# A change to a kernel

A Trainium2 kernel in Tile. Each change is traced through the code before it is run; then its result is given, and at the end why.

## The inputs

From the reference program:

~~~python
D_MODEL = 1024
BATCH = 1
SEQ = 256
DEPTH = 1
HG_HEADS = 4
HG_HEAD_K = 128
HG_HEAD_V = 128
HG_KEY = HG_HEADS * HG_HEAD_K
HG_VAL = HG_HEADS * HG_HEAD_V
GLA_HEADS = 4
GLA_HEAD_K = 64
GLA_HEAD_V = 128
GLA_KEY = GLA_HEADS * GLA_HEAD_K
GLA_VAL = GLA_HEADS * GLA_HEAD_V
GLA_GATE_RANK = 16
GLA_GATE_NORMALIZER = 16.0
MIX_WIDTH = HG_VAL + GLA_VAL
IN_SPLITS = (HG_KEY, HG_KEY, HG_VAL, HG_VAL, GLA_KEY, GLA_KEY, GLA_VAL, GLA_GATE_RANK, GLA_VAL)
IN_WIDTH = sum(IN_SPLITS)
CHUNK = 64
PEER_HEADS = 8
PEER_N_KEYS = 128
PEER_N_EXPERTS = PEER_N_KEYS * PEER_N_KEYS
PEER_QUERY_DIM = 256
PEER_HALF = PEER_QUERY_DIM // 2
PEER_TOPK = 16
PEER_BLOCK = 128
EPS = 1e-6
N_BRANCH = 4
BRANCH_W = D_MODEL // 2
DN_HEADS = 4
DN_DK = BRANCH_W // DN_HEADS
DN_DV = BRANCH_W // DN_HEADS
DN_CHUNK = 64
CONV_W = 4
GM_GROUPS = 4
GM_CH = BRANCH_W // GM_GROUPS
GM_CHUNK = 128
SW_HEADS = 8
SW_KV_HEADS = 2
SW_HD = BRANCH_W // SW_HEADS
SW_WINDOW = 128
SW_BLOCK = 128
MEM_LEN = 256
def setup_inputs(seed=0):
    out = dict(first_inputs(seed))
    for name, value in second_inputs(seed + 1).items():
        if name != "x":
            out[name + "_2"] = value
    return out
def setup_inputs(seed=0):
    import zlib
    import numpy as np
    out = dict(_drawn_inputs(seed))
    spreads = {}
    factors = {'hg_lower_logits': 4.292,
     'hg_norm_g': 3.03,
     'gla_norm_g': 2.877,
     'norm_mem_2': 6.334,
     'sinks_2': 120.897,
     'dn_norm_2': 4.532,
     'gm_norm_2': 8.0,
     'spatial_b_2': 5.462,
     'norm2_g': 2.878}
    for name, (base, spread) in spreads.items():
        noise = np.random.default_rng([zlib.crc32(name.encode()), seed]).standard_normal(out[name].shape)
        drawn = base * np.exp(spread * noise) if base else spread * noise
        out[name] = __import__('jax').numpy.asarray(drawn.astype(out[name].dtype))
    for name, factor in factors.items():
        out[name] = (out[name] * factor).astype(out[name].dtype)
    return out
~~~

## The kernel

This version passes the check below. Parts that the changes do not touch are left out, as marked.

~~~python
from contextlib import ExitStack
import numpy as np
import concourse.bass as bass
import concourse.tile as tile
from concourse import mybir
from concourse._compat import with_exitstack
F32 = mybir.dt.float32
F32R = mybir.dt.float32r
BF = mybir.dt.bfloat16
I32 = mybir.dt.int32
U32 = mybir.dt.uint32
AF = mybir.ActivationFunctionType
OP = mybir.AluOpType
AX = mybir.AxisListType
PSUM = bass.MemoryType.PSUM
P = 128
T = 256
NB = T // P
D = 1024
# ... lines 20 to 28 stand in the diff
LEVELS = (1, 2, 4, 8, 16, 32, 64)
C_N1, C_NP, C_NM, C_BG, C_HG, C_CW, C_SB = 0, 8, 16, 24, 26, 34, 82
C_END = 86
R_HN, R_GN, R_DN, R_AL, R_DT, R_SK = 0, 128, 256, 384, 388, 392
R_END = R_GM = 400
M_ID, M_TRI, M_LOW, M_UP = 0, 1, 2, 3
(G_IN, G_V, G_G, G_OUT, G_Q, G_V2, G_MEM, G_QKV, G_SWQ, G_XMQ, Z_GU, Z_GV, G_AGAIN, Z_GZ, Z_SW, Z_XM, Z_DN, G_GATE,
 G_O2, G_END) = (0, 3, 5, 7, 9, 10, 15, 17, 20, 21, 22, 23, 24, 29, 30, 31, 32, 33, 45, 47)
AGAIN = G_AGAIN - G_QKV
STREAM = (*range(10), 3, 4, *range(10, 22), *range(15, 20), *range(22, 40))
SPLIT = ((G_IN, G_Q), (Z_GU, G_AGAIN), (Z_GZ, G_END))
UP_B, UP_C, UP_M, UP_A = 0, 1, 2, 3
def run(*gens):
    live = list(gens)
    while live:
        for g in list(live):
            try:
                next(g)
            except StopIteration:
                live.remove(g)
def weave(main, fill, rate):
    due, more, i = 0.0, True, 0
    for waits in main:
        if waits is True:
            next(fill)
            yield
            continue
        due += rate(i) if callable(rate) else rate
        i += 1
        while more and due >= 1.0:
            due -= 1.0
            try:
                next(fill)
            except StopIteration:
                more = False
        yield
    yield from fill
def pace(main, step, fills, gap):
    now, wake = 0.0, {f: 0.0 for f in fills}
    def go(f):
        try:
            r = next(f)
# ... lines 71 to 83 left out
def until(d, *keys):
    for _ in range(10000):
        if all(k in d for k in keys):
            return
        yield True
    raise KeyError(keys)
def chain(*gens):
    for g in gens:
        yield from g
@with_exitstack
def kernel_body(ctx, tc, I, out, dbg=None):
    nc = tc.nc
    dbg = dbg or {}
# ... lines 97 to 102 stand in the diff
    def slot(name, dt=F32):
# ... lines 104 to 109 stand in the diff
    raw, parts = {}, {}
    state = {"next": 0, "cut": 0, "depth": 8, "ahead": 8, "share": 2}
    def is_split(i):
        return any(4 * a <= i < 4 * b for a, b in SPLIT)
    def chunks(t):
        return t.rearrange("p (c n) -> p c n", c=2)
    def load_to(n, queue=nc.sync):
        while state["next"] < min(n, 4 * G_END):
            i = state["next"]
            raw[i] = slot(f"w{i}")
            queue.dma_start(out=raw[i], in_=I["wts"][4 * STREAM[i // 4] + i % 4])
            state["next"] += 1
    def cut(x, hi, lo, eng=None):
        S.copy(hi, x)
        (eng or V).tensor_tensor(out=lo, in0=x, in1=hi.bitcast(F32), op=OP.subtract)
# ... lines 125 to 131 stand in the diff
    def wt(g, c):
        i = 4 * g + c // 2
        load_to(i + 1 + state["depth"])
        cut_to(i + 1 + state["ahead"])
        return chunks(raw[i])[:, c % 2]
    def wt2(g, c):
        wt(g, c)
        return [p[:, c % 2] for p in parts[4 * g + c // 2]]
    xv = I["x"].rearrange("o (b p) d -> p (o b) d", p=P)
    xr = [slot(f"x{b}") for b in range(NB)]
    mats = cpool.tile([P, 4, P], F32, name="mats")
    ident, tri, low, up = [mats[:, i] for i in range(4)]
    chan = cpool.tile([P, C_END], F32, name="chan")
    lvl = cpool.tile([P, 7, P], F32, name="lvl")
    w_low = slot("w_low")
    w_glow, w_gup = w_low[:, :KC * 16].rearrange("p (c n) -> p c n", c=KC), w_low[:16, 512:768]
    rows = cpool.tile([P, R_END], F32, name="rows")
    nc.sync.dma_start(out=xr[0], in_=xv[:, 0])
    nc.sync.dma_start(out=mats, in_=I["mats"])
    nc.sync.dma_start(out=xr[1], in_=xv[:, 1])
    nc.sync.dma_start(out=chan, in_=I["chan"])
    load_to(4)
    nc.sync.dma_start(out=w_glow, in_=I["w_glow"].rearrange("p (c n) -> p c n", c=KC))
    nc.sync.dma_start(out=w_gup, in_=I["gla_w_gate_up"][0])
    load_to(6)
    nc.sync.dma_start(out=rows, in_=I["rows"][:, :R_END].to_broadcast([P, R_END]))
    load_to(8)
    nc.sync.dma_start(out=lvl, in_=I["lvl"])
    def row(i, name, queue=S):
        t = slot(name)
        queue.dma_start(out=t, in_=I["gains"][i:i + 1].to_broadcast([P, D]))
# ... lines 163 to 170 left out
    G.iota(iota16, pattern=[[1, 16]], base=0, channel_multiplier=0, allow_small_or_imprecise_dtypes=True)
    def bank(name, tag="pj"):
        return psum.tile([P, 512], F32, tag=tag, name=name)
    def bank4(name, tag="ps"):
        return bank(name, tag).rearrange("p (a b) -> p a b", b=P)
    def small(name, *shape, dt=F32, bufs=2):
        return work.tile([P, *shape], dt, tag=name, name=name, bufs=bufs)
    def rstd(ss, n, scale, name, eps=EPS):
        t = small(f"rsa{n}", n)
        V.tensor_scalar(t, ss, scale, eps, op0=OP.mult, op1=OP.add)
# ... lines 181 to 185 left out
        V.tensor_single_scalar(ri, t.bitcast(I32), 1, op=OP.logical_shift_right)
        V.tensor_scalar(ri, ri, -1.0, float(0x5F3759DF), op0=OP.mult, op1=OP.add)
        for _ in range(3):
# ... lines 189 to 201 left out
        G.tensor_tensor(out=t[:, 1:2], in0=t[:, 0:1], in1=mhalf, op=OP.pow)
# ... lines 203 to 205 left out
        for nh in range(2):
# ... lines 207 to 212 left out
    def transposed(x, put, n=KC, scale=None):
        for h in range(n // 4):
            pt = bank4("pt")
            for c in range(4):
                cc = 4 * h + c
                if scale is None:
                    TE.transpose(pt[:, c], x[:, cc * P:(cc + 1) * P], ident)
                else:
                    TE.matmul(pt[:, c], x[:, cc * P:(cc + 1) * P], scale, start=True, stop=True)
            yield
            put(h, pt)
        yield
    def put_into(dst):
        def put(h, pt):
            o = dst[:, 4 * h:4 * h + 4]
            if h % 2:
                V.tensor_copy(o, pt)
            else:
                S.copy(o, pt)
        return put
    def gained(o, pt, gain, h):
        V.tensor_tensor(out=o, in0=pt, in1=gain[:, 4 * h:4 * h + 4, None].to_broadcast([P, 4, P]), op=OP.mult)
    def mm3(ps, first, second, start, stop):
        (fh, fl), (sh, sl) = first, second
        TE.matmul(ps, fh, sh, start=start, stop=False)
        TE.matmul(ps, fh, sl, start=False, stop=False)
        TE.matmul(ps, fl, sh, start=False, stop=stop)
    def proj_tok(g, xT, name, n=KC, c0=0, w0=0):
        ps = bank(name)
        for c in range(n):
            x = xT(c0 + c)
            if isinstance(x, tuple):
                mm3(ps, x, wt2(g, w0 + c), c == 0, c == n - 1)
            else:
                TE.matmul(ps, x, wt(g, w0 + c), start=c == 0, stop=c == n - 1)
            if c % 2:
                yield
        return ps
    def proj_chan(ps, g, cb, xT):
        s = slice(cb * P, (cb + 1) * P)
        for c in range(KC):
            x = xT(c)
            if isinstance(x, tuple):
                mm3(ps, [w[:, s] for w in wt2(g, c)], x, c == 0, c == KC - 1)
            else:
                TE.matmul(ps, wt(g, c)[:, s], x, start=c == 0, stop=c == KC - 1)
    def scaled(x, name):
        xs = slot(f"{name}_s")
        r = row_rstd(x, D, name, xs)
        V.tensor_scalar(xs, x, r, None, op0=OP.mult)
        return xs
    xT = [slot3(f"xT{b}", 8) for b in range(NB)]
    xh = [slot3(f"xh{i}", 4, T, F32R) for i in range(2)]
    xl = [slot3(f"xl{i}", 4, T, F32R) for i in range(2)]
    def norm1(b):
        tb = slice(b * P, (b + 1) * P)
        def put(h, pt):
            t = xT[b][:, 4 * h:4 * h + 4]
            if b == 0:
                gained(t, pt, chan[:, C_N1:C_N1 + 8], h)
            else:
                for c in range(4):
                    S.activation(t[:, c], pt[:, c], AF.Copy, scale=chan[:, C_N1 + 4 * h + c:C_N1 + 4 * h + c + 1])
            cut(t, xh[h][:, :, tb], xl[h][:, :, tb])
        xs = scaled(xr[b], f"n1{b}")
        yield
        yield from transposed(xs, put)
    def xT_all(c):
        return xh[c // 4][:, c % 4], xl[c // 4][:, c % 4]
    def xT_of(b):
        def f(c):
            return tuple(t[c // 4][:, c % 4, b * P:(b + 1) * P] for t in (xh, xl))
        return f
# ... lines 286 to 288 left out
    gls_ = slot3("gls", 2 * KC, 16, F32R)
    gls = gls_[:, :KC], gls_[:, KC:]
    def bounds():
        V.tensor_tensor(out=lb[:, 0], in0=l0, in1=l1, op=OP.max)
        V.tensor_tensor(out=lb[:, 1], in0=l0, in1=lb[:, 0], op=OP.subtract)
        V.tensor_tensor(out=lb[:, 2], in0=l1, in1=lb[:, 0], op=OP.subtract)
        S.activation(lb[:, 1:3], lb[:, 1:3], AF.Exp)
        V.tensor_tensor(out=lb[:, 3], in0=lb[:, 1], in1=lb[:, 2], op=OP.add)
        V.reciprocal(lb[:, 4], lb[:, 3])
        V.tensor_tensor(out=fb, in0=lb[:, 2], in1=lb[:, 4], op=OP.mult)
        V.tensor_scalar(fb, fb, 0.5, None, op0=OP.mult)
        V.tensor_tensor(out=fa, in0=lb[:, 1], in1=lb[:, 4], op=OP.mult)
        V.tensor_tensor(out=fa, in0=fa, in1=fb, op=OP.add)
        V.tensor_scalar(nfb, fb, -1.0, None, op0=OP.mult)
        cut(w_glow, gls[0], gls[1])
    q1 = [slot3(f"q1{b}", 6) for b in range(NB)]
    k1 = [slot3(f"k1{b}", 6) for b in range(NB)]
    f1 = [slot3(f"f1{b}", 6) for b in range(NB)]
    v1 = [slot3(f"v1{b}", 8) for b in range(NB)]
    og = [slot3(f"og{b}", 8) for b in range(NB)]
    def chan_pair(g, hh, name):
        ps = bank(name)
        for j in range(2):
            proj_chan(ps[:, j * T:(j + 1) * T], g, 2 * hh + j, xT_all)
        return ps
    def by_block(ap, b):
        return ap.rearrange("p (j b t) -> p j b t", j=2, b=NB)[:, :, b]
    def front_chan():
        two = psum.tile([P, 2, 512], F32, tag="acc", bufs=1, name="hf")
        pss = [bank("hf"), bank("hf"), two[:, 0], two[:, 1]]
        for c in range(KC):
            for cb in range(4):
                mm3(pss[cb][:, :T], [w[:, cb * P:(cb + 1) * P] for w in wt2(G_IN, c)], xT_all(c), c == 0, c == KC - 1)
        for h in range(4):
            th = small("th", 512)[:, :T]
            S.activation(th, pss[h][:, :T], AF.Tanh, scale=0.5)
            for b in range(NB):
                t = th[:, b * P:(b + 1) * P]
                V.tensor_scalar(f1[b][:, h], t, fb[:, h:h + 1], fa[:, h:h + 1], op0=OP.mult, op1=OP.add)
                V.tensor_scalar(k1[b][:, h], t, nfb[:, h:h + 1], fb[:, h:h + 1], op0=OP.mult, op1=OP.add)
        yield
        state["ahead"] = 8
        ps = bank("glow")
        for c in range(KC):
            mm3(ps[:16, :T], [w[:, c] for w in gls], xT_all(c), c == 0, c == KC - 1)
        glow = slot("glow")[:16, :T]
        V.tensor_copy(glow, ps[:16, :T])
        for hh in range(2):
            ps = chan_pair(G_IN + 1, hh, "hq")
            th = small("th", 512)
            S.activation(th, ps, AF.Tanh, scale=0.5)
            ph = slot("ph")[:, :512]
            S.activation(ph, ps, AF.Copy, scale=0.5)
            for b in range(NB):
                V.scalar_tensor_tensor(q1[b][:, 2 * hh:2 * hh + 2], by_block(th, b), 1.0, by_block(ph, b),
                                       op0=OP.add, op1=OP.mult)
            if hh == 0:
                pz = bank("gz")
                for j in range(2):
                    TE.matmul(pz[:, j * T:(j + 1) * T], w_gup[:, j * P:(j + 1) * P], glow, start=True, stop=True)
                za, zm = small("th", 512), slot("zm")[:, :512]
                for j in range(2):
                    bg = chan[:, C_BG + j:C_BG + j + 1]
                    s = slice(j * T, (j + 1) * T)
                    S.activation(za[:, s], pz[:, s], AF.Abs, bias=bg)
                    V.tensor_scalar(zm[:, s], pz[:, s], bg, 0.0, op0=OP.add, op1=OP.min)
                S.activation(za, za, AF.Exp, scale=-1.0)
                S.activation(za, za, AF.Ln, bias=one)
                V.tensor_tensor(out=zm, in0=zm, in1=za, op=OP.subtract)
                for b in range(NB):
                    S.activation(f1[b][:, 4:6], by_block(zm, b), AF.Exp, scale=1.0 / 16.0)
            yield
        ps = chan_pair(G_IN + 2, 0, "gq")
        for b in range(NB):
            S.activation(q1[b][:, 4:6], by_block(ps, b), AF.Copy, scale=64.0 ** -0.5)
        yield
        ps = chan_pair(G_IN + 2, 1, "gk")
        for b in range(NB):
            S.copy(k1[b][:, 4:6], by_block(ps, b))
        yield
    def gate_tok(dst, ps, gain):
        th = small("th", 512)
        S.activation(th, ps, AF.Tanh, scale=0.5)
        V.scalar_tensor_tensor(th, th, 1.0, ps, op0=OP.add, op1=OP.mult)
        V.tensor_tensor(out=dst, in0=th.rearrange("p (h d) -> p h d", h=4),
                        in1=gain[:, None, :].to_broadcast([P, 4, P]), op=OP.mult)
    def front_v(b):
        for half in range(2):
            if b == 0:
                ps = yield from proj_tok(G_V + half, xT_of(b), "v")
            else:
                ps = yield from proj_tok(G_V2 + half, lambda c: xT[b][:, c], "v")
            S.copy(v1[b][:, 4 * half:4 * half + 4], ps.rearrange("p (h d) -> p h d", h=4))
            yield
    def front_gate(b):
        for half in range(2):
            ps = yield from proj_tok(G_G + half, (lambda c: xT[b][:, c]) if b else xT_of(b), "g")
            gate_tok(og[b][:, 4 * half:4 * half + 4], ps, rows[:, (R_HN, R_GN)[half]:(R_HN, R_GN)[half] + P])
            yield
    s1 = slot3("s1", 8)
    G.memset(s1[:, 4:8], 0.0)
    def head_rows(h):
        return (h, 0, P) if h < 4 else (4 + (h - 4) // 2, 64 * (h % 2), 64 * (h % 2) + 64)
    def halves(t, m):
        v = t.rearrange("p a (n two m) -> p a n two m", two=2, m=m)
        return v[:, :, :, 0], v[:, :, :, 1]
    mx = {}
    def mixer_levels(b, lag):
# ... lines 397 to 400 left out
        fill = G if b == 0 else V
# ... lines 402 to 404 left out
        todo = []
        def scores(level, kt, qt):
            m = LEVELS[level - 1] if level else 0
            for i0, hs in ((0, (0, 1, 2, 3)), (4, (4, 6)), (6, (5, 7))):
# ... lines 409 to 421 left out
                todo.append((level, o, mask, ps))
        def place():
            for level, o, m, ps in todo:
# ... lines 425 to 428 left out
            todo.clear()
        scores(0, k, q)
        yield
        for m in LEVELS:
            sh = [P, 6, P // (2 * m), m]
            (p0, p1), (s0, _) = halves(pfx, m), halves(sfx, m)
# ... lines 435 to 453 left out
    def mixer_state(b):
        _, ql, kl = mx[b]
# ... lines 456 to 473 left out
    def mixer_out(b):
        sc, ql, _ = mx[b]
        mix = slot("mix")
        ss = small("ss8", 8)
        pos = []
        for g in range(2):
            po = bank4("o1")
            pos.append(po)
# ... lines 482 to 489 left out
        for g, po in enumerate(pos):
            sq = small("th", 512).rearrange("p (a b) -> p a b", a=4)
            S.activation(sq, po, AF.Square)
            V.tensor_reduce(out=ss[:, 4 * g:4 * g + 4], in_=sq, axis=AX.X, op=OP.add)
            if b == 0:
                rs.append(rstd(ss[:, 4 * g:4 * g + 4], 4, 1.0 / P, "on"))
                if g == 0:
                    V.tensor_tensor(out=mixes[g], in0=po, in1=og[b][:, 0:4], op=OP.mult)
# ... lines 498 to 500 left out
        for g, (m, r) in enumerate(zip(mixes, rs)):
            if b or g:
                V.tensor_tensor(out=m, in0=pos[g], in1=og[b][:, 4 * g:4 * g + 4], op=OP.mult)
# ... lines 504 to 507 left out
        def put(h, pt):
            cut(pt, *[t[:, 4 * h:4 * h + 4] for t in mixT])
        yield from transposed(mix, put_into(mixT) if b else put)
        for nh in range(2):
            ps = yield from proj_tok(G_OUT + nh, lambda c: mixT[:, c] if b else tuple(t[:, c] for t in mixT), "wo")
            o = xr[b][:, nh * 512:(nh + 1) * 512]
            V.tensor_tensor(out=o, in0=ps, in1=o, op=OP.add)
            if b == 0:
                if nh == 0:
                    hn[b], score["ss"] = slot("hn0"), small("ssh", 2)
                S.activation(hn[b][:, nh * 512:(nh + 1) * 512], o, AF.Square, scale=D ** -0.5,
                             accum_out=score["ss"][:, nh:nh + 1])
                load_to(4 * G_Q + 6 + 6 * nh)
            yield
        dump("h1", xr[b], lambda d: d[b * P:(b + 1) * P])
    idx = [cpool.tile([P, 8, 16], I32, name=f"idx{b}") for b in range(NB)]
    gw = [cpool.tile([P, 8, 16], F32, name=f"gw{b}") for b in range(NB)]
    act = cpool.tile([P, 8, 16], F32, name="act")
    hn, hnT, rowt, score = {}, {}, {}, {}
    def load_keys():
        rowt["n2"] = row(0, "row_n2")
        sk = [slot3(f"skT{i}", 8) for i in range(2)]
        for i in range(2):
            S.dma_start(out=sk[i], in_=I["skT"][:, i * 1024:(i + 1) * 1024].rearrange("p (h n) -> p h n", h=8))
        rowt["sk"] = sk
    def peer_norm(b):
        if b:
            hn[b] = slot(f"hn{b}")
            r = row_rstd(xr[b], D, "n2", hn[b])
            V.scalar_tensor_tensor(hn[b], xr[b], r, rowt["n2"], op0=OP.mult, op1=OP.mult)
        else:
            r = rstd2(score["ss"])
            for s in (slice(0, 512), slice(512, D)):
                V.scalar_tensor_tensor(hn[b][:, s], xr[b][:, s], r, rowt["n2"][:, s], op0=OP.mult, op1=OP.mult)
        hnT[b] = slot3(f"hnT{b}", 8)
        yield
        yield from transposed(hn[b], put_into(hnT[b]))
    def top8(src, vals, idxs, i):
        o = slice(8 * i, 8 * i + 8)
        if i:
            V.match_replace(out=src, in_to_replace=vals[:, 0:8], in_values=src, imm_value=-3.0e38)
        V.max(out=vals[:, o], in_=src)
        V.max_index(idxs[:, o], vals[:, o], src)
    def peer_scores(b, h):
        if b and (b, h // 4) not in score:
            score[b, h // 4] = slot3(f"score{h // 4}", 8)
        pq = bank("pq")
        for j in range(2):
            g, cb = divmod(2 * h + j, 4)
            proj_chan(pq[:, j * P:(j + 1) * P], G_Q + g + 2 * (g > 0), cb, lambda c: hnT[b][:, c])
            yield
        qT = small("qT", 2, P)
        S.copy(qT, pq[:, :2 * P].rearrange("p (j t) -> p j t", j=2))
        yield
        psc = bank4("psc")
        for j in range(2):
            k = 2 * h + j
            TE.matmul(psc[:, j], qT[:, j], rowt["sk"][k // 8][:, k % 8], start=True, stop=True)
        s = score[b, h // 4][:, 2 * (h % 4):2 * (h % 4) + 2] if b else small("sc2", 2, P)
# ... lines 567 to 569 left out
    def first_scores():
        ps = [bank("pq"), bank("pq")]
        qT = [small("qT", 2, P)[:, j] for j in range(2)]
        for j in range(2):
            proj_chan(ps[j][:, :P], G_Q, j, lambda c: hnT[0][:, c])
        psc = [bank("psc", "ps")[:, :P] for j in range(2)]
# ... lines 576 to 579 left out
    routed = {}
    def peer_select(b, h):
        yield from until(score, (b, "of", h))
        s = score[b, "of", h]
        tv, ti = small("tv", 2, 16), small("ti", 2, 16, dt=U32)
# ... lines 585 to 588 left out
        cand = small("cand", 16, 16, bufs=1)
        best, pos = small("best", 16), small("pos", 16, dt=U32)
        V.tensor_tensor(out=cand, in0=tv[:, 0, :, None].to_broadcast([P, 16, 16]),
                        in1=tv[:, 1, None, :].to_broadcast([P, 16, 16]), op=OP.add)
        flat = cand.rearrange("p a b -> p (a b)")
        tif = small("tif", 2, 16, dt=BF)
        def places(c0, c1):
            n, c = c1 - c0, slice(c0, c1)
            pa = small("pa", 2, 16, dt=U32)[:, :, :n]
            V.tensor_single_scalar(pa[:, 0], pos[:, c], 4, op=OP.logical_shift_right)
            V.tensor_single_scalar(pa[:, 1], pos[:, c], 15, op=OP.bitwise_and)
            paf = small("paf", 2, 16, dt=BF)[:, :, :n]
            V.tensor_copy(paf, pa)
            sel = small("sel", 2, 16)[:, :, :n]
            oh = small("oh", 2, 16, 16, bufs=1, dt=BF)[:, :, :n]
# ... lines 604 to 606 left out
            V.tensor_reduce(out=sel, in_=oh, axis=AX.X, op=OP.add)
            V.scalar_tensor_tensor(idx[b][:, h, c], sel[:, 0], 128.0, sel[:, 1], op0=OP.mult, op1=OP.add)
# ... lines 609 to 615 left out
        nm, es, ex = small("nm", 1), small("es", 1), small("ex", 16)
        S.activation(nm, best[:, 0:1], AF.Copy, scale=-1.0)
        S.activation(ex, best, AF.Exp, bias=nm, accum_out=es)
        places(8 if first else 0, 16)
        routed[b, h] = True
        yield
        V.reciprocal(es, es)
# ... lines 623 to 674 stand in the diff
                    if s == 9:
                        routed["gu"] = True
                if h == 7 and s == 15 and b + 1 < NB:
# ... lines 678 to 683 stand in the diff
            V.tensor_tensor(out=x[:, s], in0=x[:, s], in1=a.rearrange("p a n -> p (a n)")[:, s], op=OP.add)
        def scale(s):
            V.scalar_tensor_tensor(x[:, s], x[:, s], r, nf[:, s], op0=OP.mult, op1=OP.mult)
        r = halves_rstd(x, junk, (add, add))
        cut_to(4 * Z_GV + 1, G)
# ... lines 689 to 696 stand in the diff
        hh2[b] = slot3(f"hh{b}", 8, P, F32R), slot3(f"hl{b}", 8, P, F32R)
        def put(h, pt):
# ... lines 699 to 705 stand in the diff
        yield
        V.scalar_tensor_tensor(xr[b], xr[b], r, rowt["nf"], op0=OP.mult, op1=OP.mult)
        dump("x2", xr[b], lambda d: d[b * P:(b + 1) * P])
        yield
    mk, mv = {}, {}
    def memory():
        memT = []
        for b in range(NB):
            t = slot(f"mem{b}")
            S.dma_start(out=t, in_=I["mem"].rearrange("o (b p) d -> p (o b) d", p=P)[:, b])
            memT.append(slot3(f"memT{b}", 8))
            def put(h, pt):
                gained(memT[b][:, 4 * h:4 * h + 4], pt, chan[:, C_NM:C_NM + 8], h)
            ts = scaled(t, f"nm{b}")
            yield
            yield from transposed(ts, put)
        mk[0] = slot3("mk", 4, T)
        for b in range(NB):
            ps = bank("mk")
            for j in range(4):
                proj_chan(ps[:, j * P:(j + 1) * P], G_MEM, j, lambda c: memT[b][:, c])
# ... lines 727 to 729 left out
        for b in range(NB):
            ps = yield from proj_tok(G_MEM + 1, lambda c: memT[b][:, c], "mv")
# ... lines 732 to 735 left out
    def pre2(b):
        hT[b] = slot3(f"hT{b}", 8)
        def put(h, pt):
            s = slice(4 * h, 4 * h + 4)
            gained(hT[b][:, s], pt, chan[:, C_NP:C_NP + 8], h)
        xs = scaled(xr[b], f"np{b}")
        yield
        yield from transposed(xs, put)
    def pre2_cut(b):
        hh2[b] = slot3(f"hh{b}", 8, P, F32R), slot3(f"hl{b}", 8, P, F32R)
        cut(hT[b], *hh2[b])
# ... lines 747 to 785 left out
        ps = bank("swk")
# ... lines 787 to 800 left out
        ps = bank(name)
# ... lines 802 to 826 left out
        V.tensor_tensor(out=z, in0=ba[:, 4:8], in1=rows[:, R_DT:R_DT + 4], op=OP.add)
        V.scalar_tensor_tensor(g, z, -1.0, z, op0=OP.mult, op1=OP.min)
        S.activation(g, g, AF.Exp)
        S.activation(g, g, AF.Ln, bias=one)
# ... lines 831 to 834 left out
        V.scalar_tensor_tensor(g, z, 0.0, g, op0=OP.max, op1=OP.add)
        V.scalar_tensor_tensor(g, g, -1.0, nea, op0=OP.mult, op1=OP.mult)
        V.tensor_scalar(beta, beta, 0.5, 0.5, op0=OP.mult, op1=OP.add)
        yield
        ps = bank4("gc")
# ... lines 840 to 846 left out
        V.tensor_tensor(out=ekd, in0=ps[:, 0, 4:8], in1=gc, op=OP.subtract)
        S.activation(egc, gc, AF.Exp)
        S.activation(ekd, ekd, AF.Exp)
        V.tensor_scalar(hb, beta, 0.5, None, op0=OP.mult)
# ... lines 851 to 856 left out
        S.activation(dL, dL, AF.Exp, scale=-1.0)
        yield
        V.scalar_tensor_tensor(nbe, beta, -1.0, egc, op0=OP.mult, op1=OP.mult)
        V.tensor_tensor(out=dT, in0=dT, in1=tri[:, None, :].to_broadcast([P, 4, P]), op=OP.mult)
        V.tensor_tensor(out=dL, in0=dL, in1=low[:, None, :].to_broadcast([P, 4, P]), op=OP.mult)
        return beta, egc, ekd, nbe, hb, dT, dL
    st = {}
    def deltanet(b):
# ... lines 865 to 867 left out
        X = slot3("X", 8)
# ... lines 869 to 871 left out
        ps = bank4("l2p")
# ... lines 873 to 897 left out
        pq = bank4("kq")
# ... lines 899 to 901 left out
        V.tensor_tensor(out=dT, in0=pq, in1=dT, op=OP.mult)
# ... lines 903 to 912 left out
        V.tensor_tensor(out=X[:, 4:8], in0=idb, in1=Lm, op=OP.subtract)
# ... lines 914 to 922 left out
        for i in range(2, 8):
# ... lines 924 to 934 left out
            lo, hi = [h_[:, 0:4] for h_ in halves(X, LEVELS[i - 1])][0], [h_[:, 4:8] for h_ in halves(X, LEVELS[i - 1])][1]
# ... lines 936 to 982 left out
        V.tensor_reduce(out=ss, in_=o[:, 4:8], axis=AX.X, op=OP.add)
# ... lines 984 to 1006 left out
    def branch_T(n, b, z=None):
# ... lines 1008 to 1010 left out
            V.tensor_tensor(out=y, in0=y, in1=B2[z, "of", b], op=OP.mult)
# ... lines 1012 to 1015 left out
        def put(h, pt):
            cut(pt, *parts_)
        yield from transposed(y, put, n=4)
# ... lines 1019 to 1035 left out
        ps = bank4("sp")
# ... lines 1037 to 1066 left out
        V.tensor_reduce(out=m, in_=sc, axis=AX.X, op=OP.max)
        V.scalar_tensor_tensor(m, m, sc_, sk, op0=OP.mult, op1=OP.max)
        V.tensor_scalar(nm, m, -1.0, None, op0=OP.mult)
        V.tensor_tensor(out=es, in0=sk, in1=m, op=OP.subtract)
# ... lines 1071 to 1076 left out
        V.tensor_tensor(out=su, in0=su, in1=es, op=OP.add)
# ... lines 1078 to 1102 left out
        V.tensor_tensor(out=y.rearrange("p (h d) -> p h d", h=8), in0=po.rearrange("p (h d) -> p h d", h=8),
                        in1=su[:, :, None].to_broadcast([P, 8, 64]), op=OP.mult)
# ... lines 1105 to 1141 left out
        V.tensor_tensor(out=y.rearrange("p (h d) -> p h d", h=4), in0=po,
                        in1=su[:, :, None].to_broadcast([P, 4, P]), op=OP.mult)
# ... lines 1144 to 1149 left out
        for nh in range(2):
# ... lines 1151 to 1155 left out
    def merge(n):
        order = [(nh, b) for nh in range(2) for b in range(NB)] if n < 3 else [
            (nh, b) for b in range(NB) for nh in range(2)]
        for nh, b in order:
            yield from until(yT, (b, n))
            ps = yield from proj_tok(G_GATE + 3 * n + 2, lambda c: (yT[b, n][0][:, c], yT[b, n][1][:, c]), "up", n=4, w0=4 * nh)
            s = slice(nh * 512, (nh + 1) * 512)
            gt = gates[b, n][:, s]
            if n == 0:
                if nh == 0:
                    mg[b] = slot(f"mg{b}")
                V.scalar_tensor_tensor(mg[b][:, s], gt, 1.0, ps, op0=OP.add, op1=OP.mult)
            else:
                V.scalar_tensor_tensor(gt, gt, 1.0, ps, op0=OP.add, op1=OP.mult)
                V.tensor_tensor(out=mg[b][:, s], in0=mg[b][:, s], in1=gt, op=OP.add)
            yield
    fin = {}
    def finish_T(b):
        fin[b] = slot3(f"mh{b}", 8, P, F32R), slot3(f"ml{b}", 8, P, F32R)
        def put(h, pt):
            hi, lo = [t[:, 4 * h:4 * h + 4] for t in fin[b]]
            S.activation(hi, pt, AF.Copy, scale=0.5)
            V.scalar_tensor_tensor(lo, pt, 0.5, hi.bitcast(F32), op0=OP.mult, op1=OP.subtract)
        yield from transposed(mg[b], put)
    def finish(b):
        mh, ml = fin[b]
        o = slot(f"o{b}")
        ss = small("ssh", 2)
        for nh in range(2):
            ps = yield from proj_tok(G_O2 + nh, lambda c: (mh[:, c], ml[:, c]), "o2")
            S.activation(small("th", 512), ps, AF.Square, scale=D ** -0.5, accum_out=ss[:, nh:nh + 1])
            if nh:
                r = rstd2(ss)
            s = slice(nh * 512, (nh + 1) * 512)
            V.tensor_tensor(out=o[:, s], in0=ps, in1=rowt["np"][:, s], op=OP.mult)
            yield
        for nh in range(2):
            s = slice(nh * 512, (nh + 1) * 512)
            V.scalar_tensor_tensor(o[:, s], o[:, s], r, xr[b][:, s], op0=OP.mult, op1=OP.add)
            nc.sync.dma_start(out=out[0][b * P:(b + 1) * P, s], in_=o[:, s])
        yield
    def both(f, *a, **k):
        for b in range(NB):
            yield from f(*a, b, **k)
    n0, n1 = norm1(0), norm1(1)
    for g, n in ((n0, 0), (n1, 0), (n0, 0), (n1, 1), (n0, 1), (n1, 2), (n0, 3), (n1, 4)):
        next(g, None)
        cut_to(n)
    run(n0, n1)
    bounds()
    state.update(ahead=3, share=3)
    run(front_chan())
    half_gains = rows[:, :R_AL].rearrange("p (a b) -> p a b", b=P)
    V.tensor_scalar(half_gains, half_gains, 0.5, None, op0=OP.mult)
    state.update(depth=7, ahead=3)
    run(weave(chain(front_v(0), front_gate(0)), mixer_levels(0, 2), 1.0))
    state["depth"] = 0
    load_to(4 * G_Q + 2)
    load_keys()
    def front_rest():
        yield from front_gate(1)
        yield from front_v(1)
    rest = front_rest()
    def after(g, n, k):
        for h, m in ((g, n), (rest, k)):
            for _ in range(m):
                next(h, None)
    mo, pn = mixer_out(0), peer_norm(0)
    after(mo, 2, 2)
    run(mo)
    load_to(53)
    after(pn, 1, 2)
    run(pn)
    first_scores()
    run(peer_select(0, 0), mixer_state(0))
    load_to(54)
    state["pool"] = False
    def step(f, *a):
        f(*a)
        yield
    def block2_consts():
        rowt["nf"] = row(1, "row_nf")
        wsm = [slot3(f"wsm{i}", 3, 264) for i in range(3)]
        for c in range(KC):
            S.dma_start(out=wsm[c // 3][:, c % 3], in_=I["w_small"][:, c * 264:(c + 1) * 264])
# ... lines 1241 to 1245 left out
        S.dma_start(out=swT, in_=I["swT"].rearrange("p (g t) -> p g t", g=4))
        V.tensor_tensor(out=swT, in0=swT, in1=tri[:, None, :].to_broadcast([P, 4, P]), op=OP.mult)
        B2["swT"] = swT
    def routes():
        for h in range(1, 8):
            if h == 4:
                state["scored"] = True
            yield from peer_scores(0, h)
            yield from peer_select(0, h)
        for h in range(8):
            yield from peer_select(1, h)
    def shadow():
        yield from rest
        yield from mixer_levels(1, 1)
        yield from mixer_out(1)
        yield from peer_norm(1)
        for h in range(8):
            yield from until(score, (0, "of", h))
            yield from peer_scores(1, h)
        yield from step(block2_consts)
        state["depth"] = 4
        yield from memory()
        yield from until(routed, ("out", 0))
        yield from pre2(0)
        yield from small_proj(0)
        yield from qkv(0)
        yield from q_proj(G_SWQ, "swq", 0)
        yield from q_proj(G_XMQ, "xmq", 0)
        state["depth"] = 0
        yield from deltanet(0)
        yield from sliding(0)
        yield from memory_attn(0)
        pre2_cut(0)
        yield from until(routed, "gu")
        yield
        for i in range(4):
            cut_to(4 * Z_GU + 1 + i)
            yield
    def rate_routes(i):
        return 1.0 if i < 11 else 0.31
    def rate_shadow(i):
        return 0.0 if state["left"] <= LAST else 1.0 if i < 14 else 0.3 if i < 75 else 0.5 if i < 500 else 1.0
    run(weave(weave(peer(), routes(), rate_routes), shadow(), rate_shadow))
    state["pool"] = True
    rowt["gm"] = slot("row_gm")[:, :512]
    state["share"] = SHARE
    state["ahead"] = -1
    lo, sp = last_out(1), chain(spatial_u(Z_GU, "gmu", [0]), spatial_u(Z_GV, "gmv", [0]))
    next(lo)
    for _ in range(4):
        next(sp)
    next(lo)
    for _ in range(2):
        next(sp)
    run(lo, sp)
    state.update(depth=4, ahead=3)
    run(spatial_u(Z_GU, "gmu", [1]))
    run(spatial_u(Z_GV, "gmv", [1]))
    def tail_main():
        yield from small_proj(1)
        yield from qkv(1)
        yield from q_proj(G_SWQ, "swq", 1)
        yield from q_proj(G_XMQ, "xmq", 1)
        yield from z_silu(Z_GZ, "zgm")
        yield from z_silu(Z_SW, "zsw")
        yield from z_silu(Z_XM, "zxm")
        yield from z_silu(Z_DN, "zdn", gain=rows[:, R_DN:R_DN + P])
# ... lines 1313 to 1317 left out
        for waits in merge(3):
            yield waits
            i += waits is not True
            if i > 6:
                next(turned, None)
# ... lines 1323 to 1325 left out
        yield from both(branch_T, UP_C, z="zsw")
        yield from memory_attn(1)
        yield from both(branch_T, UP_M, z="zxm")
# ... lines 1329 to 1333 left out
        yield from both(branch_T, UP_A, z="zdn")
    rowt["np"] = row(2, "row_np", nc.sync)
    nc.sync.dma_start(out=rowt["gm"], in_=I["rows"][:, R_GM:R_GM + 512].to_broadcast([P, 512]))
    pace(tail_main(), 1.4, (tail_delta(), tail_spatial(0), tail_spatial(1), tail_rest()), 2.2)
    run(finish(0), finish_T(1))
    run(finish(1))
def pack(inputs):
    a = {k: np.asarray(v) for k, v in inputs.items()}
    f = np.float32
    def tiles(w):
# ... lines 1344 to 1348 left out
    o = np.concatenate([[0], np.cumsum([512, 512, 512, 512, 256, 256, 512, 16, 512])])
    hq, hf, hi, hg, gq, gk, gv, gl, gg = [w[:, o[i]:o[i + 1]] for i in range(9)]
    o = np.concatenate([[0], np.cumsum([1536, 512, 4, 4, 1024, 512, 512, 128, 128, 512, 512, 512, 4096])])
    dq, dz, db, da, guv, gz, sq, sk, sv, sz, xq, xz, gt = [w2[:, o[i]:o[i + 1]] for i in range(13)]
    main = np.concatenate([hf, hq, gq, gk, hi, gv, hg, gg], 1)
    wq = a["peer_w_q"][0]
    sq = sq.reshape(D, 2, 4, 64).transpose(0, 2, 1, 3).reshape(D, 512)
    main2 = np.concatenate([dq, sq, xq, guv, gz, sz, xz, dz], 1)
    up = a["w_up_2"][0]
    wts = [tiles(main), tiles(a["w_out"][0]), tiles(wq), tiles(a["w_mem_kv_2"][0]), tiles(main2)]
    for n in (1, 2, 3, 0):
        wts += [tiles(gt[:, 1024 * n:1024 * (n + 1)]), tiles(up[n])]
    wts += [tiles(a["w_out_2"][0])]
    def kmajor(m):
        k, n = m.shape
        return np.ascontiguousarray(m.reshape(k // P, P, n).transpose(1, 0, 2).reshape(P, -1))
    def cols(v):
        return v.reshape(-1, P).T
    chan = np.concatenate([
# ... lines 1368 to 1371 left out
    rows = np.concatenate([a["hg_norm_g"][0], a["gla_norm_g"][0], a["dn_norm_2"][0], a["a_log_2"][0],
                           a["dt_bias_2"][0], a["sinks_2"][0], a["gm_norm_2"][0]])[None]
    gains = np.stack([a["norm2_g"][0], a["norm_f_g"], a["norm_post_2"][0]])
    i = np.arange(P)
    eye = np.eye(P, dtype=f)
    tri = (i[:, None] <= i[None, :]).astype(f)
    low = (i[:, None] > i[None, :]).astype(f)
    mats = np.stack([eye, tri, low, low.T], 1)
    x = i[:, None] ^ i[None, :]
    lv = [(x >= m) & (x < 2 * m) & (i[:, None] < i[None, :]) for m in LEVELS]
    lvl = np.stack(lv, 1).astype(f)
    skT = a["peer_sub_keys"][0].reshape(16, P, P).transpose(2, 0, 1).reshape(P, 16 * P)
    swT = a["spatial_w_2"][0].transpose(2, 0, 1).reshape(P, 4 * P)
# ... lines 1385 to 1398 stand in the diff
        aps[name] = nc.dram_tensor(f"in_{name}_dram", v.shape, mybir.dt.from_np(v.dtype),
                                   kind="ExternalInput").ap()
    out = nc.dram_tensor("out_0_dram", (1, T, D), F32, kind="ExternalOutput").ap()
    with tile.TileContext(nc) as tc:
        kernel_body(tc, aps, out)
    r = _run(nc, [arrays], core_ids=[0])
    return r.results[0]["out_0_dram"]
~~~

## The check

Each version is built for the chip and then run in the instruction-level simulator with its race detector on. The run must end, and the outputs must be finite and agree with the reference within bounds. A version can fail by a data race, a semaphore race, a deadlock, NaN or inf, wrong values, a read of memory that it has not written, or a refusal by the build. The simulator fills memory that was never written with NaN and refuses most reads of bytes that still belong to an earlier tile. Tile gives a tile its slot at its first write; tiles of one tag take their slots in the order in which the code first writes them, while other ready work may be reordered; a deadlock over slots is found when the kernel is built.

## Change 1, to the kernel above

~~~diff
--- before.py
+++ after.py
@@ -20,9 +20,9 @@
 KC = D // P
 EPS = 1e-6
 NEG = -1.0e30
-AHEAD = 5
-LAG = 12
-N_SLOT = 45
+AHEAD = 3
+LAG = 2
+N_SLOT, N_PAIR = 34, 7
 ZW = 7.0
 SHARE, AH, LAST = 2, 2, 4
 SC_OF = (0, 1, 2, 3, 4, 6, 5, 7)
@@ -97,6 +97,7 @@
     V, S, G, TE = nc.vector, nc.scalar, nc.gpsimd, nc.tensor
     cpool = ctx.enter_context(tc.tile_pool(name="consts", bufs=1))
     big = ctx.enter_context(tc.tile_pool(name="big", bufs=N_SLOT))
+    pairs = ctx.enter_context(tc.tile_pool(name="pairs", bufs=N_PAIR))
     work = ctx.enter_context(tc.tile_pool(name="work", bufs=2))
     psum = ctx.enter_context(tc.tile_pool(name="psum", bufs=3, space=PSUM))
     ctx.enter_context(tc.manual_schedule())
@@ -104,6 +105,8 @@
         return big.tile([P, 1024], dt, tag="slot", name=name)
     def slot3(name, n, w=P, dt=F32):
         return slot(name, dt)[:, :n * w].rearrange("p (a b) -> p a b", b=w)
+    def pair(name, dt=F32):
+        return pairs.tile([P, 2048], dt, tag="pair", name=name)
     def dump(name, ap, view):
         if name in dbg:
             nc.sync.dma_start(out=view(dbg[name]), in_=ap)
@@ -125,7 +128,8 @@
     def cut_to(n, eng=None):
         for i in range(state["cut"], min(n, state["next"])):
             if is_split(i):
-                hi, lo = slot(f"wh{i}", F32R), slot(f"wl{i}", F32R)
+                wp = pair(f"wp{i}", F32R)
+                hi, lo = wp[:, :1024], wp[:, 1024:]
                 cut(raw[i], hi, lo, eng or (G if state["pool"] and i % state["share"] == 0 else V))
                 parts[i] = chunks(hi), chunks(lo)
         state["cut"] = max(state["cut"], min(n, state["next"]))
@@ -623,52 +627,47 @@
         V.tensor_scalar(gw[b][:, h], ex, es, None, op0=OP.mult)
         routed[b, h, "w"] = True
         yield
-    def gather(table, b, h, s):
-        t = slot(table)
-        G.indirect_dma_start(out=t, out_offset=None, in_=I[table][0],
+    def gather(b, h, s):
+        t = pair("uv")
+        G.indirect_dma_start(out=t, out_offset=None, in_=I["peer_uv"],
                              in_offset=bass.IndirectOffsetOnAxis(ap=idx[b][:, h, s:s + 1], axis=0))
         return t
     acc = {}
     def peer():
         slots = [(b, h, s) for b in range(NB) for h in range(8) for s in range(16)]
-        todo = []
-        for n in range(len(slots) + LAG):
-            if n < len(slots):
-                todo.append(("u", *slots[n]))
-            if n >= LAG:
-                todo.append(("v", *slots[n - LAG]))
-        tiles = {}
-        tiles = {}
-        for i in range(len(todo) + AHEAD):
-            state["left"] = len(todo) + AHEAD - i
-            if i < len(todo):
-                k, b, h, s = todo[i]
-                if k == "u":
-                    yield from until(routed, (b, h))
-                tiles[i] = gather("peer_" + k, b, h, s)
-            if i < AHEAD:
-                continue
-            k, b, h, s = todo[i - AHEAD]
-            t = tiles.pop(i - AHEAD)
-            if k == "u":
+        n = len(slots)
+        tiles, wv = {}, {}
+        for i in range(n + AHEAD + LAG):
+            state["left"] = 2 * (n + AHEAD + LAG - i)
+            if i < n:
+                yield from until(routed, slots[i][:2])
+                tiles[i] = gather(*slots[i])
+            yield
+            j = i - AHEAD
+            if 0 <= j < n:
+                b, h, s = slots[j]
+                t = tiles[j][:, :D]
                 V.scalar_tensor_tensor(t, t, 1.0, hn[b], op0=OP.mult, op1=OP.mult,
                                        accum_out=act[:, h, s:s + 1])
-                if s % 8 == 7:
-                    yield from until(routed, (b, h, "w"))
-                    sl = slice(s - 7, s + 1)
-                    ge = small("ge", 8)
-                    S.activation(ge, act[:, h, sl], AF.Gelu)
-                    V.tensor_tensor(out=gw[b][:, h, sl], in0=gw[b][:, h, sl], in1=ge, op=OP.mult)
-            else:
+                yield from until(routed, (b, h, "w"))
+                ge = small("ge", 1)
+                wv[j] = small("wv", 1, bufs=4)
+                S.activation(ge, act[:, h, s:s + 1], AF.Gelu)
+                S.activation(wv[j], ge, AF.Copy, scale=gw[b][:, h, s:s + 1])
+                if not on_dve(*slots[j]):
+                    dg[j] = small("dg", P, bufs=3)
+                    S.activation(dg[j], ident, AF.Copy, scale=wv[j])
+            j -= LAG
+            if j >= 0:
+                b, h, s = slots[j]
+                t = tiles.pop(j)[:, D:]
                 if h == 0 and s == 0:
                     acc[b] = psum.tile([P, 2, 512], F32, tag="acc", bufs=1, name=f"acc{b}")
-                if b == NB - 1 and h == 7 and s >= 8 and s % 2 == 0:
-                    V.scalar_tensor_tensor(xr[b], t, gw[b][:, h, s:s + 1], xr[b], op0=OP.mult, op1=OP.add)
+                if on_dve(*slots[j]):
+                    V.scalar_tensor_tensor(xr[b], t, wv[j], xr[b], op0=OP.mult, op1=OP.add)
                 else:
-                    dg = small("dg", P, bufs=3)
-                    S.activation(dg, ident, AF.Copy, scale=gw[b][:, h, s:s + 1])
                     for nh in range(2):
-                        TE.matmul(acc[b][:, nh], dg, t[:, nh * 512:(nh + 1) * 512],
+                        TE.matmul(acc[b][:, nh], dg[j], t[:, nh * 512:(nh + 1) * 512],
                                   start=h == 0 and s == 0, stop=h == 7 and s == 15)
                 if b == NB - 1 and h == 7 and 8 <= s < 12:
                     load_to(4 * Z_GU + 2 * (s - 7), S)
@@ -678,6 +677,9 @@
                     run(peer_out(b))
                     routed["out", b] = True
             yield
+    dg = {}
+    def on_dve(b, h, s):
+        return b == NB - 1 and h == 7 and s >= 8 and s % 2 == 0
     def last_out(b):
         x, junk, a, nf = xr[b], hn[b], acc[b], rowt["nf"]
         def add(s):
@@ -689,8 +691,8 @@
         yield
         r2 = halves_rstd(x, junk, (scale, scale), lambda: cut_to(4 * Z_GV + 2, V))
         dump("x2", x, lambda d: d[b * P:(b + 1) * P])
-        dg = small("dg", P, bufs=3)
-        V.tensor_scalar(dg, ident, r2, None, op0=OP.mult)
+        dr = small("dg", P, bufs=3)
+        V.tensor_scalar(dr, ident, r2, None, op0=OP.mult)
         cut_to(4 * Z_GV + 4, G)
         yield
         hT[b] = slot3(f"hT{b}", 8)
@@ -699,7 +701,7 @@
             s = slice(4 * h, 4 * h + 4)
             gained(hT[b][:, s], pt, chan[:, C_NP:C_NP + 8], h)
             cut(hT[b][:, s], *[t[:, s] for t in hh2[b]])
-        yield from transposed(x, put, scale=dg)
+        yield from transposed(x, put, scale=dr)
     def peer_out(b):
         V.tensor_tensor(out=xr[b], in0=xr[b], in1=acc[b].rearrange("p a n -> p (a n)"), op=OP.add)
         r = row_rstd(xr[b], D, "nf")
@@ -1385,14 +1387,14 @@
     r = {
         "x": a["x"], "mats": mats, "chan": chan, "rows": rows, "gains": gains, "lvl": lvl, "wts": np.concatenate(wts),
         "w_glow": kmajor(gl), "gla_w_gate_up": a["gla_w_gate_up"], "skT": skT, "swT": swT,
-        "peer_u": a["peer_u"], "peer_v": a["peer_v"], "mem": a["mem_2"],
+        "peer_uv": np.concatenate([a["peer_u"][0], a["peer_v"][0]], 1), "mem": a["mem_2"],
         "w_small": kmajor(np.concatenate([sk, sv, db, da], 1)),
     }
     return {k: np.ascontiguousarray(v) for k, v in r.items()}
 def kernel(**inputs):
     import concourse.bacc as _bacc
     from concourse.bass_utils import run_bass_kernel_spmd as _run
-    nc = _bacc.Bacc("TRN2", target_bir_lowering=False, num_devices=1)
+    nc = _bacc.Bacc("TRN2", target_bir_lowering=False, num_devices=1, dynamic_dma_scratch_size=4096)
     arrays, aps = {}, {}
     for name, v in pack(inputs).items():
         arrays[f"in_{name}_dram"] = v
~~~

### Trace

1. The hunks in order.
 - Constants: `AHEAD` 5 to 3, `LAG` 12 to 2, `N_SLOT` 45 to 34, new `N_PAIR = 7`.
 - New pool `pairs`, one tag `pair`, 7 buffers of `[P, 2048]` fp32, and the helper `pair`.
 - `cut_to`: one pair `wp{i}` replaces the two slots `wh{i}`, `wl{i}`.
 - `gather`/`peer`: one gather brings a u row and a v row into a pair. `ge` shrinks to one column, `wv` (4 buffers) is new, and `dg` is kept in a dict.
 - `last_out`: its local `dg` becomes `dr`, same tag.
 - `pack`: `peer_uv` replaces `peer_u` and `peer_v`. The DMA scratch is set to 4096.

2. Space. Before, the slots took 45 × 4096 = 184320 bytes per partition. Now 34 × 4096 = 139264 plus 7 × 8192 = 57344 make 196608, which is 12288 more. The Trainium skill's SBUF page gives a 16 KiB descriptor scratch; 16384 − 4096 = 12288, so the scratch cut returns exactly that. `wv` adds about four padded columns, 128 bytes. The full total cannot be formed because of omitted allocations, but growth is near zero.

3. Does the gather address the right bytes? `np.concatenate([a["peer_u"][0], a["peer_v"][0]], 1)` has shape [16384, 2048], and `in_=I["peer_uv"]` is indexed on axis 0 by `idx`. The tile is [P, 2048]; `tiles[j][:, :D]` is u and `[:, D:]` is v. It closes. A 128-row gather puts few descriptors on each engine, and 4096 bytes hold 256 of 16 bytes, so a single gather is not too large for the scratch.

4. Is the arithmetic kept? Previously `gw` was multiplied by Gelu of `act` and then scaled `ident`. Now `S.activation(wv[j], ge, AF.Copy, scale=gw[b][:, h, s:s + 1])` gives the same product. The wait on `(b, h, "w")` stands before the read of `gw`, so that write is already emitted. A [P, 1] scale on ScalarE is legal. The PSUM flags are unchanged: start at h = 0, s = 0 and stop at h = 7, s = 15, which is odd and so goes to the PE. Closed.

5. Small tags. At iteration i, `dg[i-3]` is written before the matmul of `dg[i-5]`. Three are live and `bufs=3` holds them. `wv` has at most two live against 4. `dg = {}` is executed before `peer()` runs, and `last_out` no longer shadows it. Closed.

6. Pairs in the peer loop. At iteration i the gather of i is issued while i−5 is still unread, so six are live and seven buffers suffice if nothing else holds a pair. Other holders come from `cut_to`. In `shadow`, `depth` is 4 during `q_proj(G_XMQ, ...)`. If that uses `wt` (body left out), i = 87 gives `load_to(92)` and `cut_to(91)`, so up to three pairs 88, 89, 90 are taken during the loop. Four remain for gathers. Gather i then waits for the matmul of i−4, whose inputs are already gathered. That alone is a stall, not a cycle.

7. Pairs in the front. `front_chan` sets `state["ahead"] = 8` after group 0, with `depth` 8.
 - Group 0 with ahead 3 cuts tiles 0 to 6.
 - Group 1, first pass: i = 4 calls `cut_to(13)` and i = 7 calls `cut_to(16)`, so `wp7` to `wp15` are emitted before the pass ends.
 - Tiles 4 to 7 are needed through all four passes (two `chan_pair` calls, two `proj_chan` each). Tiles 8 to 11 are needed through `gq` and `gk`.
 - `wp7` to `wp10` take the buffers of 0 to 3. `wp11` to `wp14` wait for 4 to 7. `wp15` waits for `wp8`.

 Is that a cycle? `wp8` is released after `gk`. `gq` needs a fourth `pj` bank after `hq`, `gz`, `hq` (3 buffers), so it needs the first `hq` read by `S.activation(th, ps, AF.Tanh, scale=0.5)`. That activation stands on ScalarE after `S.copy(hi, x)` of `wp15`. If ScalarE keeps code order, as `tc.manual_schedule()` suggests, this closes a cycle: copy of `wp15`, release of `wp8`, `gk`, `gq`, bank of `hq`, tanh, behind the copy. If the tanh may overtake the copy, the cycle opens, because its inputs are ready. Nothing printed settles which.

8. Pairs at the end of the peer phase. The split range `(Z_GU, G_AGAIN)` is tiles 88 to 95. The cuts are:
 - `shadow`: with `cut_to(4 * Z_GU + 1 + i)` for i = 0 to 3 at the latest, `wp88` to `wp91` are made;
 - `last_out`: `cut_to(4 * Z_GV + 1, G)` makes `wp92`, `cut_to(4 * Z_GV + 2, V)` makes `wp93`, `cut_to(4 * Z_GV + 4, G)` makes `wp94` and `wp95`.

 That is eight pairs, and the pool has seven. In the old code these were sixteen slots of 45.

9. When is the first of the eight released? The calls are `spatial_u(Z_GU, "gmu", [0])`, `spatial_u(Z_GV, "gmv", [0])`, then after `run(lo, sp)` `spatial_u(Z_GU, "gmu", [1])` and `spatial_u(Z_GV, "gmv", [1])`. The body is left out, but the second operands are the split `hh2[b]`, and a tuple goes to `wt2(g, ...)`, which returns `parts[4 * g + c // 2]`. With `state["ahead"] = -1` the calls cut nothing themselves, which fits cuts made beforehand. So `wp88` to `wp91` are read for block 0 and again for block 1, and `wp92` to `wp95` likewise.

 All eight are therefore live at once. `wp95` needs a buffer and the earliest release is `wp88`'s, after the first tiles of `spatial_u(Z_GU, "gmu", [1])`. Those matmuls stand on TensorE after `gmv` of block 0, which reads `wp95`. The tensor engine page of the Trainium skill says matmuls run in program order, and only LDWEIGHTS is pulled ahead. In the code's order the chain is: `wp95` write, release of `wp88`, `gmu` [1], behind `gmv` [0], which waits for `wp95`. That is a closed cycle.

10. Can the scheduler break it? It would have to place `gmu` of block 1 on TensorE ahead of the end of `gmv` of block 0, across hand-woven generators. The pair tag cannot help: gathers have ended by then and no other tag member frees a buffer. The release of `wp88` is fixed by its last reader.

11. Slots otherwise. Cut pairs no longer take slots, and gathers do not either, so 34 slots replace a use that included split slots and about six gathers. No cycle in the slot tag is visible, though full counts rest on omitted lines.

12. Weighing. Data, indices, arithmetic and space hold. The pair pool is one short for tiles 88 to 95, and the front runs with `ahead` 8 over seven pairs. Both point to a wait over slots, met at build. The front's cycle is met first if engines keep code order; the one in step 9 is the firmer. The remaining doubt is how much reordering Tile applies. The forecast is a deadlock.

Verdict before the run: it deadlocks (chance of passing: 13 in 100).

### Result

The version deadlocked.

~~~text
DeadlockException: Deadlock detected!
Tile gq_541 (needed by I-547, InstMatmult from kernel.py::241) is waiting for a slot of tag 'pj' of pool 'psum' (bufs=3); all of that tag's slots are held by gz_472, hq_382, hq_486.
Tile wp15_433 (needed by I-434, InstTensorCopy from kernel.py::126) is waiting for a slot of tag 'pair' of pool 'pairs' (bufs=7); all of that tag's slots are held by wp10_394, wp11_397, wp12_400, wp13_411, wp14_422, wp8_388, wp9_391.
If the tiles on a line above must be live at the same time, raise bufs= for their tag or give some of them another tag.
  line 1404, in kernel: with tile.TileContext(nc) as tc:
~~~

## Trying a fix

Step 7 found the front cycle: `gq_541` needs the `pj` bank of `hq_382`, while `wp15_433` needs a pair and `wp8` to `wp14` hold all seven. Steps 8 and 9 found the later one. `pair` in `cut_to` set both off, because `state["ahead"] = 8` was kept. An `ahead` of 3 keeps at most seven pairs live (4 to 10, then 8 to 14).

Two groups read by both blocks need eight pairs: tiles 88 to 95, and tiles 180 to 187 in `finish(0)` and `finish(1)`. The last of each can use two slots.

The peer loop holds six gathers. Likely `q_proj(G_XMQ, "xmq", 0)` cuts three tiles beside them, and after `s == 9` the copy of `wp91` can wait for gather 252, whose DVE reader stands behind that tile's subtract. Setting `depth` to 0 earlier and signalling at `s == 11` part them. `N_PAIR = 8` alone leaves the front at twelve.

~~~diff
--- before.py
+++ after.py
@@ -129,6 +129,9 @@
         for i in range(state["cut"], min(n, state["next"])):
             if is_split(i):
-                wp = pair(f"wp{i}", F32R)
-                hi, lo = wp[:, :1024], wp[:, 1024:]
+                if i in (4 * G_AGAIN - 1, 4 * G_END - 1):
+                    hi, lo = slot(f"wh{i}", F32R), slot(f"wl{i}", F32R)
+                else:
+                    wp = pair(f"wp{i}", F32R)
+                    hi, lo = wp[:, :1024], wp[:, 1024:]
                 cut(raw[i], hi, lo, eng or (G if state["pool"] and i % state["share"] == 0 else V))
                 parts[i] = chunks(hi), chunks(lo)
@@ -332,5 +335,5 @@
                 V.tensor_scalar(k1[b][:, h], t, nfb[:, h:h + 1], fb[:, h:h + 1], op0=OP.mult, op1=OP.add)
         yield
-        state["ahead"] = 8
+        state["ahead"] = 3
         ps = bank("glow")
         for c in range(KC):
@@ -672,5 +675,5 @@
                 if b == NB - 1 and h == 7 and 8 <= s < 12:
                     load_to(4 * Z_GU + 2 * (s - 7), S)
-                    if s == 9:
+                    if s == 11:
                         routed["gu"] = True
                 if h == 7 and s == 15 and b + 1 < NB:
@@ -1273,6 +1276,6 @@
         yield from qkv(0)
         yield from q_proj(G_SWQ, "swq", 0)
+        state["depth"] = 0
         yield from q_proj(G_XMQ, "xmq", 0)
-        state["depth"] = 0
         yield from deltanet(0)
         yield from sliding(0)
~~~

Every printed group now keeps at most seven pairs live, and each buffer is freed by work emitted before its next writer. Pool sizes are unchanged, so space is too. The two slotted tiles need two slots each: the old kernel held sixteen split slots of 45 there, so at most 29 others, and 31 fit in 34. The risks are the slot count during the peer phase, and left-out gate lines in the tail that may keep more than seven pairs. Chance of passing: 62 in 100.

The patched version deadlocked.

~~~text
DeadlockException: Deadlock detected!
Tile w44_1130 (needed by I-1131, InstDMACopy from kernel.py::123) is waiting for a slot of tag 'slot' of pool 'big' (bufs=34); all of that tag's slots are held by f11_124, hn0_1085, k11_122, kl_662, q11_120, ql_661, row_n2_990, s1_129, skT0_992, skT1_993, v10_125, w24_765, w25_776, w26_805, w27_836, w28_847, w29_876, w30_887, w31_921, w32_943, w33_958, w34_969, w35_984, w36_986, w37_988, w38_1088, w39_1090, w40_1092, w41_1094, w42_1126, w43_1128, x0_72, x1_73, xT1_112.
If the tiles on a line above must be live at the same time, raise bufs= for their tag or give some of them another tag.
  line 1407, in kernel: with tile.TileContext(nc) as tc:
~~~

### A second try, on top of the first

Both pair faults are gone. The message now names the other pool, a fault they hid: `w44_1130` waits for one of 34 slots. The change set `N_SLOT` from 45 to 34 but kept prefetches sized for 45.

`load_to(4 * G_Q + 6 + 6 * nh)` loads up to tile 47 inside `mixer_out(0)`. Twenty of the 34 holders are `w24` to `w43`, and their last readers (block 1 and the peer scores) are emitted later. `w44` to `w52` and `hnT0` would need 44 slots, and `load_to(54)` prefetches one more tile.

Those prefetches must go; `wt` loads on demand. The peer phase still wants slots, so `AHEAD = 2` leaves five live gathers, and two pairs become four slots. Seven or eight live split tiles then need at least two or three in slots: residues 1, 3 and 6 of 8.

~~~diff
--- before.py
+++ after.py
@@ -21,7 +21,7 @@
 EPS = 1e-6
 NEG = -1.0e30
-AHEAD = 3
+AHEAD = 2
 LAG = 2
-N_SLOT, N_PAIR = 34, 7
+N_SLOT, N_PAIR = 38, 5
 ZW = 7.0
 SHARE, AH, LAST = 2, 2, 4
@@ -129,5 +129,5 @@
         for i in range(state["cut"], min(n, state["next"])):
             if is_split(i):
-                if i in (4 * G_AGAIN - 1, 4 * G_END - 1):
+                if i % 8 in (1, 3, 6):
                     hi, lo = slot(f"wh{i}", F32R), slot(f"wl{i}", F32R)
                 else:
@@ -525,5 +525,5 @@
                 S.activation(hn[b][:, nh * 512:(nh + 1) * 512], o, AF.Square, scale=D ** -0.5,
                              accum_out=score["ss"][:, nh:nh + 1])
-                load_to(4 * G_Q + 6 + 6 * nh)
+                load_to(4 * G_Q + 4)
             yield
         dump("h1", xr[b], lambda d: d[b * P:(b + 1) * P])
@@ -1229,10 +1229,8 @@
     after(mo, 2, 2)
     run(mo)
-    load_to(53)
     after(pn, 1, 2)
     run(pn)
     first_scores()
     run(peer_select(0, 0), mixer_state(0))
-    load_to(54)
     state["pool"] = False
     def step(f, *a):
~~~

Space is unchanged: 38 × 4096 + 5 × 8192 = 196608. Without tiles 40 to 43 the message's 34 holders become 30, and `hnT0` makes 31 of 38. Printed windows of seven or eight split tiles hold at most five pairs, and the peer loop holds five. The old kernel left 39 slots beside its six gathers, so 38 is close. Left-out mixer and tail lines may need more slots or a longer window. Chance of passing: 57 in 100.

The patched version passed the check.

The patch cures the build's deadlock; it was not run on a chip. It gives up the front's long cut-ahead, one gather of distance, prefetches and some pairs. "Both pair faults are gone" says too much: that run stopped at a load emitted in `mixer_out(0)`, long before tiles 88 to 95. The first try also blames the kept `ahead` of 8 for both pair faults. That holds for the front only, since the eight tiles 88 to 95 need more than seven pairs whatever `ahead` is. The later shortage never showed, and the hunks for it and `AHEAD = 2` were not tested alone. The parts on `q_proj` and the slot margin guess at left-out lines.

## Why change 1 failed

Under `tc.manual_schedule()`, a blocked write holds up what stands behind it on its engine. The rule of `bufs` slots per tag, shown in the messages, decides the case. The kernel before the change also had `ahead` 8, but drew the halves from 45 `slot` buffers.

The same rule gives the second fault: a prefetched tile holds its slot until its last reader, so a prefetch must fit beside the tiles whose readers cannot run before it. The 45 slots protected those lines too.

On a chip. The build stops while the instructions are being ordered, so no program exists and nothing reaches a chip.

The trace in hindsight. The forecast of a deadlock was right, and step 7 decided it. Its doubt, "Nothing printed settles which", is settled: the tanh did not overtake the copy. Step 12 called step 9 "the firmer", yet the front cycle is the one reported.

Step 11 saw no cycle in the slot tag and left the counts open; the first try's run showed one there, which the pair cycle had hidden.

Steps 6, 9 and 10 rest in part on left-out bodies (`q_proj`, `spatial_u`), and the cycle of steps 9 and 10 was never reported. The patched version puts tiles 89, 91 and 94 of the eight in slots, so five pairs are enough for 88 to 95.

To carry over. When prefetched tiles move into a smaller pool, or their pool shrinks, compare the prefetch distance plus the tiles still to be read with `bufs`, for each tag. Then follow what stands behind the blocked write on its engine, PSUM evacuations included.
